# A change to a kernel

A Trainium2 kernel in Tile. Each change is traced through the code before it is run; then its result is given, and at the end why.

## The inputs

From the reference program:

~~~python
D_MODEL = 1024
BATCH = 1
SEQ = 1024
DEPTH = 1
DN_HEADS = 8
DN_HEAD_DIM = 128
DN_W = DN_HEADS * DN_HEAD_DIM
DN_CONV = 4
DN_CHUNK = 64
NSA_HEADS = 16
NSA_GROUPS = 4
NSA_REP = NSA_HEADS // NSA_GROUPS
NSA_HEAD_DIM = 64
NSA_W = NSA_HEADS * NSA_HEAD_DIM
NSA_KV_W = NSA_GROUPS * NSA_HEAD_DIM
CMP_LEN = 32
CMP_STRIDE = 16
CMP_HIDDEN = 2 * NSA_HEAD_DIM
SLC_LEN = 64
SLC_TOPK = 8
WINDOW = 256
ATT_QBLK = 128
SLC_QBLK = 64
D_FF = 4 * D_MODEL
IN_WIDTH = 4 * DN_W + 2 * DN_HEADS + NSA_W + 6 * NSA_KV_W + 3 * NSA_HEADS + 2 * D_MODEL
EPS = 1e-6
NEG = -1e30
FORCE = 1e9
kernel_name = "hybrid_gdn_nsa_parallel_block"
_drawn_inputs = setup_inputs
def setup_inputs(seed: int = 0) -> dict:
    key = jax.random.key(seed)
    ks = jax.random.split(key, 24)
    f32 = jnp.float32
    L = DEPTH
    def nrm(k, shape, scale):
        return jax.random.normal(k, shape, f32) * scale
    def gain(k, n):
        return 1.0 + 0.02 * jax.random.normal(k, (L, n), f32)
    dt = jnp.exp(jax.random.uniform(ks[4], (L, DN_HEADS), f32, math.log(1e-3), math.log(1e-1)))
    flat = CMP_LEN * NSA_HEAD_DIM
    return {
        "x": nrm(ks[0], (BATCH, SEQ, D_MODEL), 1.0),
        "norm_mix": gain(ks[1], D_MODEL),
        "w_in": nrm(ks[2], (L, D_MODEL, IN_WIDTH), D_MODEL ** -0.5),
        "dn_conv": nrm(ks[3], (L, DN_CONV, 3 * DN_W), DN_CONV ** -0.5),
        "dn_a_log": jnp.log(jax.random.uniform(ks[5], (L, DN_HEADS), f32, 1.0, 16.0)),
        "dn_dt_bias": dt + jnp.log(-jnp.expm1(-dt)),
        "dn_out_norm": gain(ks[6], DN_HEAD_DIM),
        "nsa_q_norm": gain(ks[7], NSA_HEAD_DIM),
        "nsa_k_norm_cmp": gain(ks[8], NSA_HEAD_DIM),
        "nsa_k_norm_slc": gain(ks[9], NSA_HEAD_DIM),
        "nsa_k_norm_win": gain(ks[10], NSA_HEAD_DIM),
        "cmp_pos_k": nrm(ks[11], (L, CMP_LEN, NSA_HEAD_DIM), 0.1),
        "cmp_w1_k": nrm(ks[12], (L, flat, CMP_HIDDEN), flat ** -0.5),
        "cmp_w2_k": nrm(ks[13], (L, CMP_HIDDEN, NSA_HEAD_DIM), CMP_HIDDEN ** -0.5),
        "cmp_pos_v": nrm(ks[14], (L, CMP_LEN, NSA_HEAD_DIM), 0.1),
        "cmp_w1_v": nrm(ks[15], (L, flat, CMP_HIDDEN), flat ** -0.5),
        "cmp_w2_v": nrm(ks[16], (L, CMP_HIDDEN, NSA_HEAD_DIM), CMP_HIDDEN ** -0.5),
        "w_proj_dn": nrm(ks[17], (L, DN_W, D_MODEL), DN_W ** -0.5),
        "w_proj_nsa": nrm(ks[18], (L, NSA_W, D_MODEL), NSA_W ** -0.5),
        "w_out": nrm(ks[19], (L, D_MODEL, D_MODEL), D_MODEL ** -0.5),
        "norm_mlp": gain(ks[20], D_MODEL),
        "w_up": nrm(ks[21], (L, D_MODEL, D_FF), D_MODEL ** -0.5),
        "w_down": nrm(ks[22], (L, D_FF, D_MODEL), D_FF ** -0.5),
    }
def setup_inputs(seed=0):
    import zlib
    import numpy as np
    out = dict(_drawn_inputs(seed))
    spreads = {}
    factors = {'norm_mix': 4.202,
     'dn_out_norm': 8.0,
     'nsa_q_norm': 8.0,
     'nsa_k_norm_cmp': 107.304,
     'nsa_k_norm_slc': 24.492,
     'nsa_k_norm_win': 25.612,
     'cmp_pos_k': 8.0,
     'cmp_pos_v': 26.704,
     'norm_mlp': 12.792}
    for name, (base, spread) in spreads.items():
        noise = np.random.default_rng([zlib.crc32(name.encode()), seed]).standard_normal(out[name].shape)
        drawn = base * np.exp(spread * noise) if base else spread * noise
        out[name] = __import__('jax').numpy.asarray(drawn.astype(out[name].dtype))
    for name, factor in factors.items():
        out[name] = (out[name] * factor).astype(out[name].dtype)
    return out
~~~

## The kernel

This version passes the check below. Parts that the changes do not touch are left out, as marked.

~~~python
from contextlib import ExitStack
from types import SimpleNamespace
import numpy as np
import concourse.bass as bass
import concourse.tile as tile
from concourse import mybir
from concourse._compat import with_exitstack
F32 = mybir.dt.float32
F32R = mybir.dt.float32r
BF16 = mybir.dt.bfloat16
AF = mybir.ActivationFunctionType
OP = mybir.AluOpType
# ... lines 13 to 15 left out
S = 1024
# ... lines 17 to 19 left out
NG = 4
NCMP = 63
DFF = 4096
EPS = 1e-6
BIG = 1e35
# ... lines 25 to 28 left out
CONST = (("ident", "tri", "blk", "ones", "anyv"), ("m1", "m2", "l1", "l2"),
         ("msel", "mwin", "okm", "addm", "hot", "gsel", "edge", "mcmp"))
def slope(h):
    return float(np.float32(2.0 ** (-8.0 * (h + 1) / 16)))
def constants():
# ... lines 34 to 41 left out
    m1 = np.where(j < i, 0, 1e30).astype(f)
    m2 = np.where(i <= j, 0, -1e30).astype(f)
# ... lines 44 to 46 left out
    msel = np.where(d >= 0, 0, BIG).astype(f)
    d = p + 256 - np.arange(384)[None, :]
    mwin = np.where((d >= 0) & (d < 256), 0, BIG).astype(f)
    pos = np.arange(8)[None, :, None] * 128 + p[:, :, None]
    cc = np.arange(64)[None, None, :]
    mcmp = np.where((pos >= cc * 16 + 31) & (cc < NCMP), 0, BIG).astype(f).reshape(128, 512)
    gsel = ((p // 32 == np.arange(4)[None, :]) & (p % 32 < 3)).astype(f)
# ... lines 54 to 56 left out
    hot = ((((p >= 80) & (p < 92)) | ((p >= 96) & (p < 112))) & (p % 4 == r)).astype(f)
# ... lines 58 to 61 left out
    okm = ((j <= bt) & ~forced).astype(f).reshape(128, 128)
    addm = np.where(forced, 1e9, np.where(j <= bt, 0.0, -1e30)).astype(f).reshape(128, 128)
    def far(pos):
# ... lines 65 to 72 left out
    kx[:, 0, 0:16] = np.where(np.arange(1024)[None] // 64 == np.arange(16)[:, None], 1e30, 0)
    kx[:, :, 16:28] = far(np.arange(1024))[:, None]
    kx[:, 0, 49:64:2] = kx[:, 0, 1:16:2]
    kx[:, 1, 48:64] = kx[:, 0, 0:16]
    for br in range(2):
        for hl in range(2):
            kx[:, br, 32 + 8 * hl + 4 * br:36 + 8 * hl + 4 * br] = -1.0
    kcc = np.zeros((4, 32, 256), f)
    kcc[:, 0:3] = far(np.arange(64) * 16 + 31).reshape(4, 3, 256)
    kcc = kcc.reshape(128, 256)
    parts = dict(ident=ident, tri=tri, blk=blk, ones=np.ones((128, 128), f), m1=m1, m2=m2, l1=l1, l2=l2, msel=msel,
                 mwin=mwin, mcmp=mcmp, hot=hot, gsel=gsel, edge=edge, anyv=anyv, okm=okm, addm=addm)
# ... lines 85 to 92 left out
def prep(I):
    f = np.float32
    I = {k: np.asarray(v, dtype=f) for k, v in I.items()}
# ... lines 96 to 105 left out
    pn = I["w_proj_nsa"][0].reshape(4, 2, 2, 64, 1024).transpose(0, 2, 1, 3, 4).reshape(1024, 1024)
# ... lines 107 to 119 left out
    return dict(
        x=con(I["x"][0].T.reshape(8, 128, 1024)), w_dn=units(dn, 32), w_gt=units(gt, 16), w_sm=units(sm, 1)[0], w_cp=units(w[:, 5136:5648], 4), w_nb=con(nb),
        w_pd=units(I["w_proj_dn"][0], 8), w_pn=units(pn, 8), w_o=units(I["w_out"][0], 8), w_u=units(I["w_up"][0], 32),
# ... lines 123 to 125 left out
def body(ctx: ExitStack, tc: tile.TileContext, A, out):
    nc = tc.nc
    V, SC, GP, PE, SY = nc.vector, nc.scalar, nc.gpsimd, nc.tensor, nc.sync
    _, AT, _, _ = constants()
# ... lines 130 to 146 left out
    def mm(o, l, r, start, stop):
        return PE.matmul(o, l, r, start=start, stop=stop, skip_group_check=True)
    def dup(ap, n):
        p = ap.shape[0]
        return ap.rearrange("p (n d) -> p n d", n=n).unsqueeze(2).to_broadcast([p, n, 2, 64])
# ... lines 152 to 154 left out
    def gemm(ps, ks):
        n = len(ks)
        for i, (lh, ll, rh, rl) in enumerate(ks):
            mm(ps, lh, rh, i == 0, False)
            mm(ps, lh, rl, False, False)
            mm(ps, ll, rh, False, i == n - 1)
    cst = {}
    def load_consts(pool, i):
        n = f"cst{i}"
        w = A[n].shape[1] if i < 2 else AT["mcmp"][1]
# ... lines 165 to 195 left out
    GP.memset(mhalf, -0.5)
    def rsqrt(o, ss, scale, eps):
        n = ss.shape[1]
        V.tensor_scalar(o, ss, scale, eps, op0=OP.mult, op1=OP.add)
        GP.tensor_tensor(o, o, mhalf[:ss.shape[0], :n], OP.pow)
    def root_rows(sa, ps, tag, sb, r4, rd=None):
        p = ps.tile([128, 512], F32, name=tag)
        for i in range(4):
            mm(p[:, i:i + 1], sa[:, i * 128:(i + 1) * 128], K("ones")[:, 0:1], True, True)
        rsqrt(r4, p[:, 0:4], 1.0 / D, EPS)
        d = sb.tile([128, 512], F32, name="rd" if rd is None else "tmp", bufs=rd or 1)
        d = d.rearrange("p (a b) -> p a b", a=4)
        V.tensor_tensor(d, ident.unsqueeze(1).to_broadcast([128, 4, 128]),
                        r4.unsqueeze(2).to_broadcast([128, 4, 128]), OP.mult)
        p = ps.tile([128, 512], F32, name=tag)
        mm(p, K("ones"), flat(d), True, True)
# ... lines 212 to 229 left out
    def unit(src):
        ks = []
        for i in range(2):
            wr = wp.tile([128, 4, 128], F32, name="wr", bufs=3)
            SY.dma_start(wr, src[:, 4 * i:4 * i + 4])
            ks += parts(wr)
        return ks
    hh = PL.hp.tile([128, 8, S], F32R, name="hh")
    hl = PL.hp.tile([128, 8, S], F32R, name="hl")
    def proj(ps, ks, half):
        sl = slice(half * 512, (half + 1) * 512)
        gemm(ps, [(ks[k][0], ks[k][1], hh[:, k, sl], hl[:, k, sl]) for k in range(8)])
# ... lines 242 to 261 left out
    def x_sums(half):
        sa = [PL.pa.tile([128, 512], F32, name=f"sa{i}") for i in range(2)]
        for k in range(8):
# ... lines 265 to 269 left out
            (GP if half or k >= 4 else V).tensor_tensor(sa[k // 4], sa[k // 4], sq, OP.add)
        V.tensor_tensor(sa[0], *sa, OP.add)
# ... lines 272 to 317 left out
    def gating():
# ... lines 319 to 323 left out
        V.tensor_scalar(gates, gates, 0.5, 0.5, op0=OP.mult, op1=OP.add)
        gv = gates.rearrange("p t (h c) -> p t h c", c=3)
        V.tensor_tensor(gv[:, :, :, 0], gv[:, :, :, 0], K("anyv").unsqueeze(2).to_broadcast([128, 8, 16]), OP.mult)
        th = pb.tile([128, 8, NT], F32, name="th")
        act(th, ext[:, :, 0:8].rearrange("p t h -> p h t"), AF.Tanh, scale=0.5)
        V.tensor_scalar(beta, th, 0.5, 0.5, op0=OP.mult, op1=OP.add)
        V.tensor_scalar(hbeta, th, 0.25, 0.25, op0=OP.mult, op1=OP.add)
        xa = pb.tile([128, 8, NT], F32, name="xa")
        V.tensor_tensor(xa, ext[:, :, 8:16].rearrange("p t h -> p h t"),
                        rows[:, 8:16].unsqueeze(2).to_broadcast([128, 8, NT]), OP.add)
# ... lines 334 to 340 left out
        V.tensor_scalar(s1, e, 2.0, None, op0=OP.add)
# ... lines 342 to 347 left out
        for i in (13, 11, 9, 7, 5, 3):
            V.scalar_tensor_tensor(ln, ln, 1.0 / i, s2, op0=OP.add, op1=OP.mult)
        V.scalar_tensor_tensor(ln, ln, 1.0, s1, op0=OP.add, op1=OP.mult)
        V.tensor_scalar(ln, ln, 2.0, None, op0=OP.mult)
        V.scalar_tensor_tensor(ln, xa, 0.0, ln, op0=OP.max, op1=OP.add)
        V.tensor_tensor(ln, ln, na.unsqueeze(2).to_broadcast([128, 8, NT]), OP.mult)
        pg = PL.pc.tile([128, 64], F32, name="c")
        mm(pg, K("tri"), ln.rearrange("p h t -> p (h t)"), True, True)
        act(gc, pg.rearrange("p (h t) -> p h t", t=NT))
        pg = PL.pc.tile([128, 64], F32, name="c")
        mm(pg, K("blk"), ln.rearrange("p h t -> p (h t)"), True, True)
# ... lines 359 to 374 left out
        ps = gtile()
# ... lines 376 to 383 left out
    def cmp_hidden(u, i):
# ... lines 385 to 390 left out
        for j in range(4):
            l = 8 * i + 2 * j
            o = 64 * (l % 16) + l // 16
            mm(CX["h", u], w1[:, j, :], x.rearrange("p (g c) -> p g c", g=2)[:, :, o:o + NCMP],
               i == 0 and j == 0, i == 3 and j == 3)
        if u % 2 == 0:
# ... lines 397 to 400 left out
            V.tensor_tensor(t_ if i else p, w1,
                            CX["pos", v][:, 4 * i:4 * i + 4].unsqueeze(2).to_broadcast([128, 4, 128]), OP.mult)
            if i:
                V.tensor_tensor(p, p, t_, OP.add)
    def cmp_act(u):
        pb = PL.pb
        bp = PL.pc.tile([128, 1], F32, name="c")
        for j in range(4):
            mm(bp, CX["pb", u][:, j, :], K("ones")[:, 0:1], j == 0, j == 3)
# ... lines 410 to 417 left out
        V.scalar_tensor_tensor(b.rearrange("p a b c -> p (a b c)"), b.rearrange("p a b c -> p (a b c)"), 0.044715,
                               a.rearrange("p a b c -> p (a b c)"), op0=OP.mult, op1=OP.add)
        act(b, b, AF.Tanh, scale=float(np.float32(np.sqrt(2 / np.pi))))
        V.scalar_tensor_tensor(b.rearrange("p a b c -> p (a b c)"), b.rearrange("p a b c -> p (a b c)"), 1.0,
                               a.rearrange("p a b c -> p (a b c)"), op0=OP.add, op1=OP.mult)
        CX["b", u] = b
    def cmp_out(u):
        pb = PL.pb
        pc = PL.pc.tile([128, 4, 64], F32, name="c")
        for o in (0, 64) if u else (0,):
            for g in range(NG):
                mm(pc[o:o + NCMP, g, :], CX["b", u][:, g // 2, g % 2, :], CX["w2", u], True, True)
        if u == 1:
            GP.memset(vcb, 0.0)
# ... lines 432 to 439 left out
        V.tensor_reduce(ss[:NCMP], sq[:NCMP], axis=AX.X, op=OP.add)
        rk = pb.tile([64, 4], F32, name="krk")
        rsqrt(rk[:NCMP], ss[:NCMP], 1.0 / 64, EPS)
        V.tensor_tensor(kr[:NCMP], kr[:NCMP], rk[:NCMP].unsqueeze(2).to_broadcast([NCMP, 4, 64]), OP.mult)
        V.tensor_tensor(kr[:NCMP], kr[:NCMP], rows[:NCMP, 16:80].unsqueeze(1).to_broadcast([NCMP, 4, 64]), OP.mult)
        kcs = pb.tile([64, NG, 2, 64], F32, name="pt")
        GP.memset(kcs, 0.0)
        V.tensor_copy(kcs[:NCMP], dup(kr[:NCMP].rearrange("p a b -> p (a b)"), 4))
        CX["kcs"] = kcs
    def cmp_keys():
# ... lines 450 to 452 left out
        GP.memset(kcb, 0.0)
# ... lines 454 to 476 left out
    GP.memset(zer, 0.0)
# ... lines 478 to 485 left out
    def b3(ap, n=128):
        return ap.unsqueeze(2).to_broadcast([128, 4, n])
    def bm(n):
        return K(n).unsqueeze(1).to_broadcast([128, 4, 64])
# ... lines 490 to 494 left out
    for a in zs:
        GP.memset(a, 0.0)
# ... lines 497 to 499 left out
    for a in qks:
        GP.memset(a, 0.0)
# ... lines 502 to 507 left out
    def four(l, r):
        p = PL.ps.tile([128, 4, r.shape[2]], F32, name="s")
        for i in range(4):
            mm(p[:, i, :], l[:, i, :], r[:, i, :], True, True)
        return p
    def each(l, r):
        p = PL.ps.tile([128, 4, 64], F32, name="s")
        for i in range(4):
            for q in Q2:
                mm(p[q, i, :], l[q, i, :], r[q, i, :], True, True)
        return p
    def pairs(l, r):
        p = PL.ps.tile([128, 4, 64], F32, name="s")
        for i in range(4):
            for q in Q2:
                mm(p[q, i, :], l[:, i, q], r[:, i, q], True, True)
# ... lines 524 to 533 left out
    def head(h, s0):
# ... lines 535 to 542 left out
        def conv(s, half):
# ... lines 544 to 556 left out
            for i in (2, 1, 0):
                V.scalar_tensor_tensor(a2, xp[:, i:i + 512], cols[:, c0 + i:c0 + i + 1], a2,
                                       op0=OP.mult, op1=OP.add)
            th = xp[:, 0:512]
            act(th, a2, AF.Tanh, scale=0.5)
            V.scalar_tensor_tensor(a2, th, 1.0, a2, op0=OP.add, op1=OP.mult)
            H["ac", s, half] = ac
        def k_natural(half):
# ... lines 565 to 569 left out
            V.tensor_reduce(ss, sq, axis=AX.X, op=OP.add)
# ... lines 571 to 574 left out
        def k_turn(half):
# ... lines 576 to 582 left out
            GP.tensor_tensor(kb, kn, b3(beg[:, h, sl]), OP.mult)
            H["kbe", half] = kb
            k2 = t4("ke", 3)
            GP.tensor_tensor(k2, kn, b3(ek[:, h, sl]), OP.mult)
# ... lines 587 to 594 left out
            V.tensor_tensor(dt, ut, bm("m2"), OP.add)
            act(dt, dt, AF.Exp)
            V.tensor_tensor(ut, ut, bm("m1"), OP.add)
            act(ut, ut, AF.Exp, scale=-1.0)
            GP.tensor_tensor(ut, ut, b3(beta[:, h, sl], 64), OP.mult)
            H["dm", half] = ut
        def k_k(half):
# ... lines 602 to 605 left out
            GP.tensor_tensor(n1, dm, bm("l1"), OP.mult)
            n2 = t4("n2", 2, 64)
            GP.tensor_tensor(n2, dm, bm("l2"), OP.mult)
            H["n", half] = (n1, n2)
        def blocks():
# ... lines 611 to 613 left out
            X = xi[:, 0]
# ... lines 615 to 617 left out
            for j in range(15):
                n, m = 15 - j, j + 1
                tm = xt[:, 0:n * m].rearrange("p (a b) -> p a b", a=n)
                V.tensor_tensor(tm, ab[:, j + 1:, j:j + 1].to_broadcast([64, n, m]),
                                X[:, j:j + 1, :m].to_broadcast([64, n, m]), OP.mult)
# ... lines 623 to 635 left out
        def q_sums(half):
# ... lines 637 to 639 left out
            for i in range(4):
                for q, o in (Q2, Q2[::-1]):
                    mm(ps[o, i:i + 1], sq[:, i, q], K("ones")[:, 0:1], True, True)
# ... lines 643 to 646 left out
        def k_q(half):
# ... lines 648 to 651 left out
            GP.tensor_tensor(w[:, :, 64:192], ac, H["gcB"].rearrange("p (t c) -> p t c", c=128)[:, S4[half]],
# ... lines 653 to 659 left out
        def gate(half):
# ... lines 661 to 666 left out
            V.scalar_tensor_tensor(flat(s_), flat(s_), 1.0, flat(z_), op0=OP.add, op1=OP.mult)
# ... lines 668 to 681 left out
        def u_w(half):
# ... lines 683 to 685 left out
            for i in range(4):
                for q in Q2:
                    mm(p[q, i, :], z[q, i, q], vb[q, i, :], True, True)
# ... lines 689 to 694 left out
        def chunk(c):
# ... lines 696 to 703 left out
            if St is None:
                V.tensor_copy(vn[P_], u[P_, i, :])
            else:
                mm(ps, H["wq", half][:, i, q * 128:(q + 1) * 128], St, True, False)
                V.tensor_tensor(vn[P_], u[P_, i, :], ps[P_], OP.subtract)
            if c < 15:
                p2 = PL.pc.tile([128, 128], F32, name="c")
                mm(p2, H["ke", half][:, i, :], vn, True, True)
                H["S"] = Sn = PL.p2.tile([128, 128], F32, name="St", bufs=2)
                if St is None:
                    V.tensor_copy(Sn, p2)
                else:
                    V.scalar_tensor_tensor(Sn, St, H["gl"][:, c:c + 1], p2, op0=OP.mult, op1=OP.add)
            k = 64 * (i + q)
            mm(ps, H["qk", half].rearrange("p a b -> p (a b)")[:, k:k + 128], vn, St is None, True)
            act(o[Q_, i, :], ps[Q_], AF.Copy, scale=H["rq", half][Q_, i:i + 1])
        def out_norm(half):
# ... lines 721 to 724 left out
            V.tensor_reduce(ss, sq, axis=AX.X, op=OP.add)
            rsqrt(ss, ss, 1.0 / 128, EPS)
            GP.tensor_tensor(o, o, b3(ss), OP.mult)
# ... lines 728 to 772 left out
            act(x, x, AF.Tanh, scale=0.5)
            SY.dma_start(dst[:, half * 512:(half + 1) * 512], x)
        return prep, [lambda s, i=i: at(s, 1, go, i) for i in range(2)]
    def fill_nb(u):
        w, X = [], {}
        def prep():
            for kp in range(4):
                wr = wp.tile([128, 2, 256], F32, name="wr", bufs=3)
                SY.dma_start(wr, A["w_nb"][u, kp])
                wh = wp.tile([128, 2, 256], F32R, name="wh", bufs=WB)
                wl = wp.tile([128, 2, 256], F32R, name="wl", bufs=WB)
                split(wr, wh, wl)
                w.append((wh, wl))
        def go(t):
            tk = slice(t * 128, (t + 1) * 128)
            ps = gtile(256)
            gemm(ps, [(hh[:, k, tk], hl[:, k, tk], w[k // 2][0][:, k % 2], w[k // 2][1][:, k % 2])
                      for k in range(8)])
            x = PL.p2.tile([128, 256], F32, name="nx", bufs=4)
            act(x, ps, AF.Copy, scale=col_r[:, t:t + 1])
            if u in (2, 3):
                SY.dma_start(nvd[u - 2, tk, :], x)
                return
            sq = flat(t4("tmp", 1))[:, 0:256]
            act(sq, x, AF.Square)
            ss = PL.p2.tile([128, 4], F32, name="fss", bufs=2)
            V.tensor_reduce(ss, sq.rearrange("p (a b) -> p a b", a=4), axis=AX.X, op=OP.add)
            rsqrt(ss, ss, 1.0 / 64, EPS)
            x4 = x.rearrange("p (a b) -> p a b", a=4)
            V.tensor_tensor(x4, x4, ss.unsqueeze(2).to_broadcast([128, 4, 64]), OP.mult)
            X[t] = x
        def turn(t):
            tk = slice(t * 128, (t + 1) * 128)
            x = X.pop(t)
            pt = PL.pt.tile([128, 2, 128], F32, name="tp")
            for i in range(2):
                PE.transpose(pt[:, i, :], x[:, i * 128:(i + 1) * 128], ident)
            o = PL.p2.tile([128, 2, 128], F32, name="fo", bufs=2)
            if u < 2:
                act(o, pt, AF.Copy, scale=cols[:, 18 + u:19 + u])
            else:
                act(o, pt, AF.Copy, scale=qcol)
            d = 4 + 2 * u if u < 2 else 2 * u
            SY.dma_start(nsd[d:d + 2, :, tk].rearrange("a p t -> p a t"), o)
        def plan(s, j):
            for t in (2 * j, 2 * j + 1):
                at(s, 1, go, t)
                if u not in (2, 3):
                    at(s + 2, -0.5 + 0.1 * (t % 2), turn, t)
        return prep, [lambda s, j=j: plan(s, j) for j in range(4)]
    nbs = [fill_nb(u) for u in range(8)]
    gts = [fill_rows(A["w_gt"][u], gtd[u]) for u in range(16)]
    s = 10
    for h in range(NDN):
        head(h, s)
        last = s
        s += 8
        fills = gts if h == 7 else nbs[6:] if h == 6 else [nbs[h], gts.pop(0)]
        for prep_, go_ in fills:
            at(s - 2, 2, prep_)
            for go in go_:
                go(s)
                s += 1
    END, FULL = last + 24, last + 28
    def tail_b():
        shut("pb")
        pool("pf", side="right")
        pool("p2", side="right")
        for i in range(2):
            vns.append(PL.p2.tile([128, 128], F32, name=f"vn{i}", bufs=1))
            GP.memset(vns[i], 0.0)
    def tail_c():
        shut("pc", "ps", "pt", "gb", "pd", "p2")
        del PL.gb
        for n, b in (("S", 2), ("T", 2), ("m", 2), ("o", 1)):
            bank("p" + n, b)
        pool("pn")
    def tail_d():
        shut("pf", "hp")
        pool("pr", side="right")
# ... lines 853 to 872 stand in the diff
        V.tensor_copy(flat(maskb), raw)
        gsel = pn.tile([128, 64], F32R, name="gsel")[:, 0:NG]
        V.tensor_copy(gsel, K("gsel"))
        raw = pn.tile([128, 256], F32, name="junk", bufs=2)
        SY.dma_start(raw, A["kcc"])
        far = pn.tile([128, 256], F32R, name="far")
        V.tensor_copy(far, raw)
        QC = [[pn.tile([128, 4, 128], F32R, name=f"qc{i}{j}") for j in range(4)] for i in range(2)]
        for t in range(8):
            a = QC[t // 4][t % 4]
            V.tensor_copy(a[64:96], hot[64:96])
            V.tensor_copy(a[96:128].rearrange("p r (h c) -> p r h c", h=2), K("edge")[96:128, 2 * t:2 * t + 2]
                          .unsqueeze(1).unsqueeze(3).to_broadcast([32, 4, 2, 64]))
        nsp = [pn.tile([128, 80], F32, name=f"nsp{i}") for i in range(2)]
        for a in nsp:
            GP.memset(a, 0.0)
        mts = [pn.tile([128, 112], F32R, name=f"mts{i}") for i in range(2)]
        for a in mts:
            V.tensor_copy(a, nsp[0][:, 0:1].to_broadcast([128, 112]))
        O = PL.po.tile([128, 4, 128], F32, name="o")
    def keys(g):
        p = PL.pr if g % 2 else PL.pn
        ks = p.tile([128, 2, S], F32R, name="ks")
        kd = p.tile([128, 2, S], F32R, name="kd")
        vv = p.tile([128, NT, 2, 128], F32, name="vv")
        GP.memset(vv[:, :, :, 64:65], 1.0)
        kk[g] = ks, kd, vv
        keys_half(g, 0)
    def keys_half(g, c):
        ks, kd, _ = kk[g]
        sl = slice(c * 512, (c + 1) * 512)
        src = nsd[4 + g // 2:8:2, 64 * (g % 2):64 * (g % 2) + 64, sl].rearrange("b p t -> p b t")
        ra, rb = [PL.pn.tile([128, 2, 512], F32, name=n) for n in ("ra", "rb")]
        SY.dma_start(ra[0:64], src)
        SY.dma_start(ra[64:128], A["kx"][g, :, :, sl].rearrange("b p t -> p b t"))
        SY.dma_start(rb[0:64], src)
        SY.dma_start(rb[64:128], src)
        act(ks[:, :, sl], ra)
        act(kd[:, :, sl], rb)
        V.tensor_tensor(kd[0:64, :, sl], rb[0:64], f(kd[0:64, :, sl]), OP.subtract)
    def values_of(g):
        for br in range(2):
            SY.dma_start(kk[g][2][:, :, br, 0:64],
                         nvd[br, :, 64 * g:64 * g + 64].rearrange("(t p) c -> p t c", p=128))
    def queries(g, t):
        raw = PL.pn.tile([128, 4, 128], F32, name="qraw", bufs=3)
        src = nsd[8 + 2 * g:10 + 2 * g, :, t * 128:(t + 1) * 128].rearrange("a (r d) t -> d (a r) t", r=2)
        SY.dma_start(raw[0:64], src)
        SY.dma_start(raw[64:128], src)
        return raw
    def g2(ap):
        return ap.rearrange("p a b -> p (a b)")
    def at3(when, fn, *args):
        if when < 0:
            when = max(1.6 * when, 1e-3 * when - 4.9)
        at(FULL + 1 + when, 0.5, fn, *args)
    kk = {}
    def mtile(*shape):
        return PL.pm.tile(list(shape), F32, name="m")
    times, ends = [], []
    def finish_items():
        for e, join, turn_out, turn_store, br in ends:
            e = min([x for x in times if x >= e], default=e) + 1e-6
            at3(e + 0.08, join, br)
            if br:
                at3(e + 0.3, turn_out)
                at3(e + 0.4, turn_store)
    def item(i, g, t):
        X = {}
        adds = V if i == 31 else GP
        gt = gates[:, t, 12 * g:12 * g + 12].rearrange("p (r c) -> p r c", c=3)
        spans = []
        for br in range(2):
            t0 = 0 if br == 0 else max(0, t - 2)
            spans.append((t0, t + 1 - t0))
        def load():
            if t == 0:
                keys(g)
            X["qr"] = queries(g, t)
            X["qn"] = qn = PL.pn.tile([128, 2, 128], F32, name="qn", bufs=2)
            SY.dma_start(qn, nsd[8 + 2 * g:10 + 2 * g, :, t * 128:(t + 1) * 128].rearrange("a p t -> p a t"))
        def parts():
            qr = X["qr"]
            X["qd"] = qd = PL.pn.tile([128, 4, 128], F32R, name="qd", bufs=5)
            act(qd, qr)
            act(qc()[0:64], qr[0:64])
            V.tensor_tensor(qd[64:128], qr[64:128], f(qd[64:128]), OP.subtract)
        def qc():
            return QC[t // 4][t % 4]
        def cmp_scores():
            psc = mtile(128, 4, 64)
            mm(g2(psc), gsel[:, g:g + 1].to_broadcast([128, 128]), far, True, False)
            mm(psc, identb, maskb[:, t:t + 1, :].to_broadcast([128, 4, 64]), False, False)
            for a in range(2):
                mm(g2(psc[:, 2 * a:2 * a + 2, :]), X["qn"][:, a, :], kcb[:, g, :], False, True)
            pc = PL.pn.tile([128, 4, 64], F32, name="pc", bufs=4)
            mx = PL.pn.tile([128, 4], F32, name="cmx", bufs=2)
            sm = PL.pn.tile([128, 4], F32, name="csm", bufs=2)
# ... lines 971 to 973 left out
                act(pc[:, o, :], psc[:, r, :], AF.Exp, scale=-1.0, bias=mx[:, r:r + 1], accum_out=sm[:, o:o + 1])
            X["pc"], X["sm"] = pc, sm
        def cmp_choose():
            pc, sm = X["pc"], X["sm"]
            rc = PL.pn.tile([128, 4], F32, name="rc", bufs=4)
            V.reciprocal(rc, sm)
            if t >= 4:
                pp = PL.pn.tile([128, 4, 64], F32, name="pp", bufs=2)
                V.scalar_tensor_tensor(pp, pc, FLT_MIN, pc, op0=OP.is_ge, op1=OP.mult)
                V.tensor_tensor(pp, pp, rc.unsqueeze(2).to_broadcast([128, 4, 64]), OP.mult)
                V.scalar_tensor_tensor(pp, pp, FLT_MIN, pp, op0=OP.is_ge, op1=OP.mult)
                pr = PL.pn.tile([128, 16, 4], F32, name="pr", bufs=2)
                V.tensor_reduce(pr.rearrange("p a b -> p (a b)"), pp.rearrange("p r c -> p c r"), axis=AX.X, op=OP.add)
                im = PL.pn.tile([128, 16], F32, name="im", bufs=2)
                V.tensor_reduce(im, pr[:, :, 0:3], axis=AX.X, op=OP.add)
                V.scalar_tensor_tensor(im, pr[:, :, 3], 0.5, im, op0=OP.mult, op1=OP.add)
                V.scalar_tensor_tensor(im[:, 1:16], pr[:, 0:15, 3], 0.5, im[:, 1:16], op0=OP.mult, op1=OP.add)
                V.tensor_tensor(im, im, okm[:, t, :], OP.mult)
                V.tensor_tensor(im, im, addm[:, t, :], OP.add)
                m8 = PL.pn.tile([128, 8], F32, name="m8", bufs=2)
                V.max(m8, im)
                V.match_replace(im, m8, im, -3e38)
                V.tensor_scalar(nsp[t % 2][:, 64:80], im, -2e38, None, op0=OP.is_gt)
            V.tensor_tensor(rc.rearrange("p (b a) -> p b a", b=2), rc.rearrange("p (b a) -> p b a", b=2),
                            gt.rearrange("p (a b) c -> p b a c", a=2)[:, :, :, 0], OP.mult)
            X["rc"] = rc
        def choice():
            X["ch"] = p = mtile(80, 128)
            PE.transpose(p, nsp[t % 2], ident)
        def choice_rows():
            p = X["ch"]
            act(qc()[64:80], p[64:80].unsqueeze(1).to_broadcast([16, 4, 128]))
        def cmp_turn():
            p = mtile(128, 2, 128)
            for b in range(2):
                PE.transpose(p[:, b, :], g2(X["pc"][:, 2 * b:2 * b + 2, :]), ident)
            X["pT"] = p
        def cmp_part():
            p = X["pT"]
            X["pT"] = pT = PL.pn.tile([128, 2, 128], F32, name="PT", bufs=2)
            act(pT, p)
        def cmp_values():
            pT = X["pT"]
            p = mtile(128, 256)
            for b in range(2):
                mm(p[:, b * 128:(b + 1) * 128], pT[:, b, :], vcb[:, g, :], True, True)
            X["acc"] = p
        def cmp_out():
            p = X["acc"].rearrange("p (a b) -> p a b", a=4)
            X["acc"] = acc = PL.pn.tile([128, 4, 64], F32, name="acc", bufs=4)
            V.tensor_tensor(acc, p, X["rc"].unsqueeze(2).to_broadcast([128, 4, 64]), OP.mult)
        def peak(br, r, a, b):
            t0, n = spans[br]
            w = b - a
            if "mx" not in X:
                X["mx"] = PL.pn.tile([128, 2, 4], F32, name="mx", bufs=2)
                if t >= 4:
                    X["mx2"] = PL.pn.tile([128, 4], F32, name="mx2", bufs=2)
            ps = PL.pS.tile([128, 512], F32, name="S")
            mm(ps[:, :w], qc()[0:96, r, :], kk[g][0][0:96, br, t0 * 128 + a:t0 * 128 + b], True, True)
            mask = msel[:, 128 * (7 - t):] if br == 0 else mwin[:, 128 * (3 - n):]
            junk = PL.pn.tile([128, 512], F32, name="junk", bufs=2)
            o = X["mx2"][:, r:r + 1] if a else X["mx"][:, br, r:r + 1]
            V.tensor_tensor_reduce(junk[:, :w], ps[:, :w], mask[:, a:b], 1.0, 3e38, OP.add, OP.min, o)
        def peaks():
            mx = X["mx"]
            if t >= 4:
                V.tensor_tensor(mx[:, 0], mx[:, 0], X["mx2"], OP.min)
            mt = mts[i % 2]
            V.tensor_copy(mt[:, 96:104], g2(mx))
            V.tensor_tensor(mt[:, 104:112], g2(mx), f(mt[:, 96:104]), OP.subtract)
        def peak_rows():
            X["pk"] = p = mtile(112, 128)
            PE.transpose(p, f(mts[i % 2]), ident)
        def peak_set():
            p = X["pk"]
            for r in range(4):
                act(qc()[96:112, r, :], p[96:112], AF.Copy, scale=hot[96:112, r, 0:1])
        def weights(br, k):
            ks, kd, vv = kk[g]
# ... lines 1054 to 1065 stand in the diff
            P = X.pop((br, k))
            for r in range(4):
                for q in Q2:
                    mm(O[q, 2 * (r % 2) + r // 2, 0:65], P[:, r, q], vv[:, k, br, 0:65], first and r == 0, last)
        def join(br):
            c = PL.pr.tile([128, 64], F32, name="coef", bufs=2)[:, 0:4]
            V.reciprocal(c, O[:, :, 64])
            V.tensor_tensor(c.rearrange("p (b a) -> p b a", b=2), c.rearrange("p (b a) -> p b a", b=2),
                            gt.rearrange("p (a b) c -> p b a c", a=2)[:, :, :, br + 1], OP.mult)
            b = PL.pr.tile([128, 4, 64], F32, name="bs", bufs=2)
            V.tensor_tensor(b, O[:, :, 0:64], c.unsqueeze(2).to_broadcast([128, 4, 64]), OP.mult)
            acc = X["acc"]
            adds.tensor_tensor(acc, acc, b, OP.add)
        def turn_out():
            X["out"] = p = mtile(128, 2, 128)
            for b in range(2):
                PE.transpose(p[:, b, :], g2(X["acc"][:, 2 * b:2 * b + 2, :]), ident)
        def turn_store():
            o = PL.pr.tile([128, 2, 128], F32, name="ot", bufs=2)
            act(o, X["out"])
            SY.dma_start(ond[2 * g:2 * g + 2, :, t * 128:(t + 1) * 128].rearrange("a p q -> p a q"), o)
        at3(i - 5, load)
        if t == 0:
            at3(i - 2.3, values_of, g)
            at3(i - 1.5, keys_half, g, 1)
        at3(i - 3.2, parts)
        at3(i - 2.75, cmp_scores)
        at3(i - 2.5, cmp_choose)
        at3(i - 2.2, cmp_turn)
        at3(i - 2.1, cmp_part)
        at3(i - 1.95, cmp_values)
        at3(i - 1.85, cmp_out)
        if t >= 4:
            at3(i - 1.7, choice)
            at3(i - 1.6, choice_rows)
        pk = []
        for br in range(2):
            n = spans[br][1]
            cut = [0, n] if n <= 4 else [0, (n + 1) // 2, n]
            pk += [(br, r, a * 128, b * 128) for a, b in zip(cut, cut[1:]) for r in range(4)]
        for j, args in enumerate(pk):
            at3(i - 1.47 + 1.0 * j / len(pk), peak, *args)
        at3(i - 0.42, peaks)
        at3(i - 0.3, peak_rows)
        at3(i - 0.2, peak_set)
        tiles = [(0, k) for k in [t] + list(range(t))]
        tiles += [(1, k) for k in [t, t - 2, t - 1] if k >= 0]
        n = len(tiles)
        lag = min(0.3, 2.5 / n)
        for j, (br, k) in enumerate(tiles):
            at3(i + j / n, weights, br, k)
            first = j == 0 or tiles[j - 1][0] != br
            last = j == n - 1 or tiles[j + 1][0] != br
            j0 = j - (0 if br == 0 else t + 1)
            e = i + (j + (j0 % 2 == 0 and not last)) / n + lag
            times.append(e)
            at3(e, values, br, k, first, last)
            if last:
                ends.append((e, join, turn_out, turn_store, br))
    D_ = {}
    def dn_rows(half):
        D_["o", half] = oh, ol = [PL.pr.tile([128, 8, 512], F32R, name=n) for n in ("oh", "ol")]
        for k in range(0, 8, 2):
            raw = PL.pn.tile([128, 2, 512], F32, name="ra" if k % 4 else "rb")
            SY.dma_start(raw, odd[k:k + 2, :, half * 512:half * 512 + 512].rearrange("a p t -> p a t"))
            split(raw, oh[:, k:k + 2], ol[:, k:k + 2])
    def dn_weights(half, c):
        D_["w", half, c] = unit(A["w_pd"][c])
    def dn_part(half, c, j):
        oh, ol = D_["o", half]
        ks = D_["w", half, c]
        if j == 0:
            D_["y"] = PL.ga.tile([128, 512], F32, name="g")
        for k in (2 * j, 2 * j + 1):
            mm(D_["y"], ks[k][0], oh[:, k], k == 0, False)
            mm(D_["y"], ks[k][0], ol[:, k], False, False)
            mm(D_["y"], ks[k][1], oh[:, k], False, k == 7)
    def dn_gate(half, c):
        sl = slice(half * 512, half * 512 + 512)
        th = PL.pr.tile([128, 512], F32, name="th", bufs=1)
        SY.dma_start(th, gtd[c, :, sl])
        V.scalar_tensor_tensor(th, th, 1.0, D_["y"], op0=OP.add, op1=OP.mult)
# ... lines 1148 to 1165 left out
    shut("pn", "cq")
# ... lines 1167 to 1173 left out
    def t512(p, name, bufs=None):
        return p.tile([128, 512], F32, name=name, **({} if bufs is None else dict(bufs=bufs)))
    rows_o, mixes, ks = [], [], {}
# ... lines 1177 to 1184 left out
    def ns_merge(c, half):
        if c not in ks:
            ks[c] = unit(A["w_pn"][c])
# ... lines 1188 to 1192 left out
        py = t512(PL.pq, "V")
        gemm(py, [(*ks[c][k], oh[:, k], ol[:, k]) for k in range(8)])
        V.scalar_tensor_tensor(th, th, 1.0, py, op0=OP.add, op1=OP.mult)
        GP.tensor_tensor(md, md, th, OP.add)
# ... lines 1197 to 1208 left out
    def out_proj(half, c):
        mh, ml = mixes[half]
        if half == 0 or c >= CB:
            ks[c] = unit(A["w_o"][c])
# ... lines 1213 to 1215 left out
        ps = t512(PL.pq, "V")
        gemm(ps, [(*ks[c][k], mh[:, k], ml[:, k]) for k in range(8)])
        V.tensor_tensor(x, x, ps, OP.add)
# ... lines 1219 to 1222 left out
        else:
            sq = t512(PL.pw, "tmp", 2)
            act(sq, x, AF.Square)
            (V if half else GP).tensor_tensor(sums[half], sums[half], sq, OP.add)
    def root(half):
        return root_rows(sums[half], PL.pq, "Q", PL.pw, PL.p5.tile([128, 4], F32, name="r4", bufs=1), 2)
    def sub(o, a, b, eng=None):
        (eng or GP).tensor_tensor(o, a, b, OP.subtract)
# ... lines 1231 to 1240 left out
    def norm_second(r):
# ... lines 1242 to 1271 left out
        for j in range(4):
            parts_of("B22", b22[j], j, GP)
        yield
    def weights_of(blocks, p, home):
# ... lines 1276 to 1282 left out
        if p == 5:
            GP.tensor_tensor(a21, a21, a22, OP.add)
# ... lines 1285 to 1330 left out
    def up_mm(n, p):
# ... lines 1332 to 1339 left out
        for k in range(4):
            ck = slice(k * 128, (k + 1) * 128)
            first, last = k == 0 and p in (1, 2, 4, 5), k == 3
            mm(ps, wh[:, ck], b[:, k], first, False)
            mm(ps, wh[:, ck], b[:, 4 + k], False, False)
            mm(ps, wl[:, ck], b[:, k], False, last)
# ... lines 1346 to 1349 left out
        elif p == 4:
            x = t512(PL.p5, "c", 8)
            V.tensor_tensor(x, U[n, 7], ps, OP.add)
            up_out(n, 2, x)
        else:
            x = U.pop((n, {2: 1, 5: 7, 3: 6}[p]))
            V.tensor_tensor(x, x, ps, OP.add)
            up_out(n, {2: 1, 5: 3, 3: 0}[p], x)
        if n_sum is not None:
# ... lines 1359 to 1399 left out
    def down_mm(n, i, p):
# ... lines 1401 to 1406 left out
        for j in range(4):
            ps = DP[key][j]
            cj = slice(j * 128, (j + 1) * 128)
            mm(ps, wh[:, cj], ah, fresh and i == 0, False)
            mm(ps, wh[:, cj], al, False, False)
            mm(ps, wl[:, cj], ah, False, i == J - 1)
        if i < J - 1:
            return
        for j in range(4):
            for m, h in ADDS[p]:
                c = 4 * m + j
                x = X1[c, h]
                V.tensor_tensor(x, x, DP[key][j], OP.add)
# ... lines 1420 to 1427 left out
    def down_loads(q):
# ... lines 1429 to 1432 left out
        elif q < 16:
            down_load(0, q - 8, "a21")
            down_load(0, q - 8, "a22")
        elif q < 24:
            x_load(q - 16, 1)
        elif q < 28:
# ... lines 1439 to 1442 left out
    def prepare(to, ahead):
        nonlocal ready
        while ready < min(to, len(order) + len(dorder)):
# ... lines 1446 to 1448 left out
            else:
                down_loads(q) if ahead is None else ahead.append(q)
# ... lines 1451 to 1493 left out
~~~

## The check

Each version is built for the chip and then run in the instruction-level simulator with its race detector on. The run must end, and the outputs must be finite and agree with the reference within bounds. A version can fail by a data race, a semaphore race, a deadlock, NaN or inf, wrong values, a read of memory that it has not written, or a refusal by the build. The simulator fills memory that was never written with NaN and refuses most reads of bytes that still belong to an earlier tile. Tile gives a tile its slot at its first write; tiles of one tag take their slots in the order in which the code first writes them, while other ready work may be reordered; a deadlock over slots is found when the kernel is built.

## Change 1, to the kernel above

~~~diff
--- before.py
+++ after.py
@@ -853,20 +853,17 @@
     at(14, -9, tail_b)
     at(END, -9, tail_c)
     at(FULL + 0.95, -9, tail_d)
-    msel = mwin = mcmp = okm = addm = hot = identb = capd = capw = maskb = gsel = far = QC = nsp = mts = O = None
+    msel = mwin = mcmp = okm = addm = hot = identb = maskb = gsel = far = QC = nsp = mts = O = None
     def sparse_setup():
-        nonlocal msel, mwin, mcmp, okm, addm, hot, identb, capd, capw, maskb, gsel, far, QC, nsp, mts, O
+        nonlocal msel, mwin, mcmp, okm, addm, hot, identb, maskb, gsel, far, QC, nsp, mts, O
         pn = PL.pn
         load_consts(pn, 2)
         msel, mwin = K("msel"), K("mwin")
         okm = K("okm").rearrange("p (t c) -> p t c", t=8)
         addm = K("addm").rearrange("p (t c) -> p t c", t=8)
         hot = K("hot").rearrange("p (r q) -> p r q", r=4)
-        identb, capd, capw = [pn.tile([128, 128], BF16, name=f"cb{i}") for i in range(3)]
+        identb = pn.tile([128, 128], BF16, name="cb")
         V.tensor_copy(identb, K("ident"))
-        for o, sign, base in ((capd, 1, 0), (capw, -1, -1)):
-            GP.memset(o, 0.0)
-            GP.affine_select(o, o, [[sign, 128]], OP.is_ge, 1e30, base=base, channel_multiplier=-sign)
         maskb = pn.tile([128, 8, 64], BF16, name="maskb")
         raw = pn.tile([128, 512], F32, name="junk", bufs=2)
         SY.dma_start(raw, A["cst2"][:, AT["mcmp"][1]:])
@@ -1054,12 +1051,13 @@
             kt = slice(k * 128, (k + 1) * 128)
             ps = PL.pT.tile([128, 4, 128], F32, name="T")
             mm(g2(ps), kd[:, br, kt], g2(X["qd"]), True, False)
-            cap = capd if k == t else capw if br == 1 and k == t - 2 else None
-            mm(g2(ps), ks[:, br, kt], g2(qc()), False, cap is None)
-            if cap is not None:
-                mm(ps, identb, cap.unsqueeze(1).to_broadcast([128, 4, 128]), False, True)
+            mm(g2(ps), ks[:, br, kt], g2(qc()), False, True)
             P = PL.pr.tile([128, 4, 128], F32, name="P", bufs=6)
             act(P, ps, AF.Exp, scale=-1.0)
+            if k == t:
+                GP.affine_select(P, P, [[0, 4], [1, 128]], OP.is_ge, 0.0, base=0, channel_multiplier=-1)
+            elif br == 1 and k == t - 2:
+                GP.affine_select(P, P, [[0, 4], [-1, 128]], OP.is_ge, 0.0, base=-1, channel_multiplier=1)
             X[br, k] = P
         def values(br, k, first, last):
             vv = kk[g][2]
~~~

### Trace

1. The hunks, in the diff's order.
 - Declaration and `nonlocal` lines: the names `capd` and `capw` go.
 - `sparse_setup`: three BF16 [128,128] tiles `cb0`..`cb2` in pool `pn` become one tile `cb`, held by `identb`. Two `GP.memset` and two `GP.affine_select` go.
 - `weights`: the third matmul (`identb` by `cap`) into PSUM tile `T` goes, and the second matmul now always carries stop=True.
 - `weights`: after `act(P, ps, AF.Exp, scale=-1.0)`, a `GP.affine_select` works in place on the SBUF tile `P` [128,4,128] F32 (pool `pr`, tag `P`, bufs=6). It runs for `k == t`, and for `br == 1 and k == t - 2`.

2. Names. Is a removed name still read? In the printed lines `capd` and `capw` were read by the `for o, sign, base` loop in `sparse_setup` and by the `cap = ...` line, and both go. `identb` is still read in `cmp_scores` as `mm(psc, identb, maskb[...])`, and `V.tensor_copy(identb, K("ident"))` writes it first. Two BF16 tiles fewer in `pn` lower the space needed, so no sum is due.

3. Accumulation group in `T`. The tile is 4*128*4 = 2048 bytes per partition, one bank. The first matmul has start=True over all 512 columns, and the second has start=False, stop=True. The Trainium skill says that the last-matmul flag changes nothing on hardware, and the first still clears the bits. The group is complete at the second matmul in every trip, and `act` reads after it. Closed by `mm(g2(ps), ks[:, br, kt], g2(qc()), False, True)`.

4. Legality of the new instruction. GpSimd may not touch PSUM. `P` comes from `PL.pr.tile`, which is opened by `pool("pr", side="right")`, while the banks are made by `bank(...)`, so the operand is in SBUF. The pattern `[[0, 4], [1, 128]]` has counts 4 and 128, matching the free dims of `P`. The removed code used the same instruction on a BF16 [128,128] tile with one pair; here it is F32 with two pairs, and input and output coincide element by element. Nothing printed refuses that.

5. Which elements are kept? The stationary operand is `ks[:, br, kt]`, so a PSUM partition p is a key of tile k, and the free index is (head r, query j).
 - Old `capd`: sign 1, base 0, multiplier -1. It kept 0 where j - p >= 0, else 1e30. With `scale=-1.0`, 1e30 gives exp(-1e30) = 0.
 - New, `k == t`: 0*r + j - p >= 0 keeps `P`, else 0.0. At p=0, j=0 it is kept; at p=1, j=0 it becomes 0; at p=127, j=127 it is kept. Same set.
 - Old `capw`: sign -1, base -1, multiplier 1, so it kept p - j - 1 >= 0. New: -1 + p - j >= 0. At p=0, j=0 it becomes 0; at p=1, j=0 it is kept; at p=127, j=127 it becomes 0. Same set.
 The old `cap` chose `capd` first for `k == t`; the new `if/elif` has the same order. The selected sets agree.

6. Ordering. `act` writes `P` on ScalarE, `affine_select` reads and writes it on GpSimd, and TensorE reads it in `values` through `X[br, k]`. All three use the tracked tile, so the framework places the waits. The select is in the same partitions for input and output, so no Q7 core reads another core's partitions. `values` is scheduled later than `weights` for the same j. The slot of tag `P` is freed after those matmuls, and at most a couple of such tiles are pending by `j0 % 2` and `lag`, against 6 buffers. No new cycle appears: the select needs only `P`, already written.

7. What does the exponential now receive? This is the moved piece: formerly forbidden pairs got +1e30 before `Exp`, now they get the real score. Is that score bounded?
 The shift per query is put into `qc()[96:112]` by `peak_set` from `peaks`. `peak` forms `OP.add` of `mask` and then `OP.min`, where `mask` is `msel` or `mwin`. `msel` holds BIG = 1e35 where d < 0, and `mwin` holds it outside 0 <= d < 256. So the minimum of the negated scores, that is the peak, is taken over permitted keys only. A future key is not bounded by it.

8. First trip by hand: t=0, br=1, k=0, query j=0. The window permits just key 0, since p - key >= 0. After the shift, key 0 gives exponent 0. Key p in 1..127 gives s(0,p) - s(0,0), with s the true score.
 Sizes: `nsa_q_norm` is about 8 and `nsa_k_norm_win` about 25.6 after the factors. With RMS-normalised q and k of 64 elements, a dot product has spread about 8 * 25.6 * sqrt(64), near 1640; even divided by sqrt(64) that is about 205. A difference of two such scores spreads over near 290. Fp32 `Exp` overflows above an argument of about 88.7.
 Among 127 future keys the chance that none beats key 0 by 89 is slight for one query, and 16 heads and the next queries repeat the trial. The slope term does not help: extended to a future key, a linear distance bias leans towards that key rather than away.

9. Does anything else cap those keys? For br=0, `kx[:, 0, 0:16]` adds 1e30 by 64-key block, with the choice rows and `edge` rows. Those act on whole blocks, not on the triangle inside a query's own block. At t=0, query 0, keys 1..63 share the own block with key 0, with k gain about 24.5, spread about 196. For br=1 the printed `kx` rows 48:64 carry the block values too, so at most the other half-block is capped; 63 future keys in the own block remain. The full `edge` constant is left out, but a query must keep its own block to keep its own key, so the triangle inside it is uncapped. Step 8's count falls from 127 to 63 keys and its finding stands.

10. A middle trip, t=4, br=1, k=2 (`t - 2`). Query j permits p > j in this tile. Keys p <= j are older than the window, not in the peak, and again can exceed it by hundreds. For j=127 all 128 keys of the tile are outside. The last t=7 is the same.

11. Consequence. `act(P, ps, AF.Exp, scale=-1.0)` writes +inf to `P` at many masked positions. The Trainium skill puts +Inf for exp at +Inf input, and states high saturation beyond the threshold; fp32 has no finite value for e^500. The select then replaces these by 0.0 if it truly selects rather than multiplies; then `values` sees finite numbers and the final outputs would agree, by step 5. If it were a product, inf * 0 would be NaN. In either case an inf stands in an intermediate tile, where the earlier version kept every exponential at or near 1 or below.

12. Weighing. Mask sets, legality, order, slots and the accumulation group all close. The one fault met is the overflow in the `Exp` of unmasked future and out-of-window keys, certain on every schedule with these gains and first met in the first item's `weights`. The remaining doubt is whether an inf in an SBUF tile that is overwritten before use counts; the failure list names NaN or inf, without limiting it to outputs. Forecast: failure by inf on the way.

Verdict before the run: it produces NaN or inf (chance of passing: 27 in 100).

### Result

The version produced NaN or inf.

~~~text
NonfiniteError: dt.float32@T_11670_set:[[512, 128], [1, 512]]_acted has 434 nonfinite elements, 0.6622314453125%
~~~

## Trying a fix

Steps 7 and 11 found it: forbidden keys, absent from the peak, reach `Exp` uncapped. The 434 nonfinite elements, 0.662% of the message's 512 by 128 = 65536, lie in the acted contents of tile `T`, before any select. The exponent needs a finite bound on the masked tiles.

~~~diff
--- before.py
+++ after.py
@@ -1054,5 +1054,8 @@
             mm(g2(ps), ks[:, br, kt], g2(qc()), False, True)
             P = PL.pr.tile([128, 4, 128], F32, name="P", bufs=6)
-            act(P, ps, AF.Exp, scale=-1.0)
+            masked = k == t or br == 1 and k == t - 2
+            if masked:
+                V.tensor_scalar(P, ps, -60.0, None, op0=OP.max)
+            act(P, P if masked else ps, AF.Exp, scale=-1.0)
             if k == t:
                 GP.affine_select(P, P, [[0, 4], [1, 128]], OP.is_ge, 0.0, base=0, channel_multiplier=-1)
~~~

With `ps` held at or above -60, `Exp` receives at most 60 and returns about 1e26, finite, which the select turns into 0.0. Permitted scores lie near or above zero after the peak shift, so the floor should not touch them. `P` is only written earlier, with no new tile. The main risk is the two-pair select itself, which the first run may never have reached, or an order of waits on VectorE; both seem small. Chance of passing: 87 in 100.

The patched version passed the check.

The run confirms that a floor of -60 before `Exp` keeps every activated tile finite and that the outputs still agree; the two-pair select now passes in the simulator, while the patched version was not run on a chip. The patch cures the fault and keeps the mask after the exponential and off TensorE. It gives up one thing: masked tiles take a VectorE pass from PSUM into `P` before `act`.

## Why change 1 failed

The deciding rule, that an infinite activation result fails even in an intermediate tile, comes from the message and the check's text. Before the change, `mm(ps, identb, cap...)` added 1e30 to forbidden pairs, so the shift from `peak_set` had to cover only permitted keys.

The Trainium skill (ScalarE activation tables) has inputs at or above the high threshold take the high saturation cubic, and ±0, NaN and ±∞ take special results. Whether a chip's final output would have suffered depends on whether the select replaces or multiplies.

The trace in hindsight. Steps 7 and 11 decided it. Two steps are false in part: step 8 says "First trip by hand: t=0, br=1", but `tiles` begins with `(0, k)`, so the first trip is t=0, br=0, k=0; step 9 treats that branch. Step 8's 127 keys were already cut to 63 in step 9. The score size in step 8 guesses at a division by 8, and its slope remark rests on the left-out `far`; step 9 leans on the left-out `edge`. Step 6's "at most a couple" is too low: at t=7, `n` is 11 and the `values` call for the first tile is placed at 3.5/11, after four `weights` calls, so four `P` tiles are pending, still within the 6 buffers. The failing run settles that an infinite activation result in an intermediate tile fails the check. The patched version's pass bears out the mask sets of step 5, but gives the select only finite values, so it does not settle whether the select would have cleaned an inf.

To carry over. When a mask moves from before an exponential to after it, check whether the subtracted maximum also covers the masked entries; if it covers only the permitted ones, the masked ones can overflow before the mask removes them.
